# A change to a kernel

A Trainium2 kernel in Tile. Each change is traced through the code before it is run; then its result is given, and at the end why.

## The inputs

From the reference program:

~~~python
D_MODEL = 1024
BATCH = 1
SEQ = 1024
DEPTH = 2
DEC_BATCH = 8
DEC_SEQ = 4
PAST_LEN = 8192
PAGE_SIZE = 128
D_MIX = D_MODEL
D_POOL = D_MIX // 4
D_CONV = D_MIX // 4
D_MLA = D_MIX - D_POOL - D_CONV
POOL_WINDOWS = (2, 4, 8, 16)
POOL_GROUPS = len(POOL_WINDOWS)
POOL_GW = D_POOL // POOL_GROUPS
POOL_MAX = max(POOL_WINDOWS)
CONV_W = 3
N_HEADS = 4
V_DIM = D_MLA // N_HEADS
NOPE = 64
ROPE = 32
Q_LORA = 256
KV_LORA = 128
ROPE_THETA = 10000.0
QBLK = 128
EPS = 1e-6
NEG = -1e30
SM_SCALE = 1.0 / math.sqrt(NOPE + ROPE)
COL_WIDTHS = (D_POOL, D_POOL, D_CONV, D_CONV, D_CONV, D_CONV, Q_LORA, KV_LORA, ROPE, D_MLA)
D_IN = sum(COL_WIDTHS)
kernel_name = "hybrid_pool_conv_mla_decoder_step"
~~~

The reference program's inputs, by name, type and shape:

~~~text
x_prompt: float32 [1, 1024, 1024]
x_sample: float32 [8, 4, 1024]
cache_latent: float32 [2, 640, 128, 128]
cache_krope: float32 [2, 640, 128, 32]
state_pool: float32 [2, 8, 15, 256]
state_conv: float32 [2, 8, 2, 256]
page_table: int32 [8, 64]
c_prompt: float32 [1, 1024]
c_sample: float32 [8, 1024]
norm_g: float32 [2, 1024]
w_ada: float32 [2, 1024, 3072]
b_ada: float32 [2, 3072]
w_in: float32 [2, 1024, 2464]
pool_w: float32 [2, 4, 64, 64]
pool_scale: float32 [2, 256]
conv_w: float32 [2, 3, 256]
q_norm_g: float32 [2, 256]
w_uq: float32 [2, 256, 384]
qn_g: float32 [2, 64]
qr_g: float32 [2, 32]
kv_norm_g: float32 [2, 128]
kr_g: float32 [2, 32]
w_uk: float32 [2, 128, 256]
kn_g: float32 [2, 64]
w_uv: float32 [2, 128, 512]
w_out: float32 [2, 1024, 1024]
~~~

## The kernel

This version passes the check below. Parts that the changes do not touch are left out, as marked.

~~~python
import math
from contextlib import ExitStack
import numpy as np
import concourse.bass as bass
import concourse.tile as tile
from concourse import mybir
F32 = mybir.dt.float32
F32R = mybir.dt.float32r
BF16 = mybir.dt.bfloat16
I32 = mybir.dt.int32
AF = mybir.ActivationFunctionType
ALU = mybir.AluOpType
AX = mybir.AxisListType
PSUM = bass.MemoryType.PSUM
DRAM = bass.MemoryType.DRAM
D = 1024
SEQ = 1024
DEPTH = 2
NB = 8
NT = 4
NS = NB * NT
TOK = NS + SEQ
PAST = 8192
PAGE = 128
NPAGES = PAST // PAGE
NPOOL = 640
NH = 4
NOPE = 64
ROPE = 32
HD = NOPE + ROPE
EPS = 1e-6
# ... lines 32 to 34 left out
QW = 416
# ... lines 36 to 39 left out
KPC = 272
ADA = [o + 2 * c + i for c in range(4) for o in (8, 0) for i in range(2)] + list(range(16, 24))
def _build(nc, tc, a, ctx):
    v, s, g, te = nc.vector, nc.scalar, nc.gpsimd, nc.tensor
    s.preload_act_table_set("natural_log_exp_and_others")
    cp = ctx.enter_context(tc.tile_pool(name="cp", bufs=1))
# ... lines 46 to 48 left out
    dp = ctx.enter_context(tc.tile_pool(name="dp", bufs=1, space=DRAM))
    def slot(name):
        return big.tile([128, 4, TOK], F32, tag="B", name=name)
    def slot_r(name):
        return big.tile([128, 4, TOK], F32R, tag="B", name=name)
    def banks(stage):
        psum.close()
        pools.append((psum.enter_context(tc.tile_pool(name=f"pp{len(pools)}", bufs=1, space=PSUM, reuse_waits="tile")),
# ... lines 57 to 59 left out
        return pp.tile([128, 2, 512], F32, tag="kp", name=name, bufs=n)
# ... lines 61 to 66 left out
    def f(ap):
        return ap.bitcast(F32)
# ... lines 69 to 71 left out
        def tile(self, shape, *_, **__):
            n = int(np.prod(shape[1:]))
            x = self.t[0:shape[0], self.o:self.o + n]
            self.o += n
            if len(shape) == 3:
                x = x.rearrange("p (a b) -> p a b", a=shape[1])
            elif len(shape) == 4:
                x = x.rearrange("p (a b c) -> p a b c", a=shape[1], b=shape[2])
            return x
    def act(out, in_, func, **k):
        s.activation(out, in_, func, **k)
    def tt(out, x, y, op, e=None):
        (e or v).tensor_tensor(out, x, y, op)
    def mul(out, x, y, e=None):
        tt(out, x, y, ALU.mult, e)
    def add(out, x, y, e=None):
        tt(out, x, y, ALU.add, e)
    def sub(out, x, y, e=None):
        tt(out, x, y, ALU.subtract, e)
    def split(h, lo, src, e=None):
        s.copy(h, src)
        sub(lo, src, f(h), e)
# ... lines 94 to 104 left out
    cT = cp.tile([128, 8, 32], F32, name="cTt")
# ... lines 106 to 108 left out
    rep16, bmask, pq4 = part["rep16"][0:16], part["bmask"], part["pq4"]
# ... lines 110 to 112 left out
    epsT = cp.tile([128, 1], F32, name="epsT")
    v.memset(epsT, EPS)
    ones = cp.tile([128, 128], F32, name="ones")
    v.memset(ones, 1.0)
    negs = cp.tile([128, 128], F32, name="negs")
    v.memset(negs, -1.0)
    ident = cp.tile([128, 128], F32, name="ident")
    v.tensor_copy(ident, part["ident"])
    bmask16 = cp.tile([128, 2, 128], BF16, name="bmask16")
    v.tensor_copy(bmask16[:, 0], ident)
# ... lines 123 to 130 stand in the diff
    v.memset(poolw, 0.0)
    mod = [cp.tile([128, 24, 9], F32, name=f"mod{l}") for l in range(DEPTH)]
    us = cp.tile([128, 2, NB, 19], F32, name="us")
    vs = cp.tile([128, 2, NB, 6], F32, name="vs")
    def turn_f(out, in_):
        te.transpose(out, in_, ident)
    def rstd(out, ms, inv_n, tmp, e=None):
        e = e or v
        t0, t1 = tmp
        act(t0, ms, AF.Ln, scale=inv_n, bias=epsT)
        act(t0, t0, AF.Exp, scale=-0.5)
        mul(out, t0, t0, e)
        v.tensor_scalar(t1, ms, -0.5 * inv_n, -0.5 * EPS, ALU.mult, ALU.add)
        mul(out, out, t1, e)
        v.scalar_tensor_tensor(out, out, 1.5, t0, ALU.add, ALU.mult)
# ... lines 146 to 152 left out
    def proj(wts, xc, name):
        ps = [(ps2(name + "a"), ps1(name + "b")) for _ in wts]
        for k in range(8):
            hi, lo = xc(k)
# ... lines 157 to 166 left out
    def proj_chunk(o, wt, xc, c, ks=range(8)):
        for k in ks:
            hi, lo = xc(k)
# ... lines 170 to 172 left out
    def mm3(out, lh, ll, rh, rl, start=True, stop=True):
        te.matmul(out, lh, rh, start=start, stop=False)
        te.matmul(out, lh, rl, start=False, stop=False)
        te.matmul(out, ll, rh, start=False, stop=stop)
    with tc.tile_pool(name="sc", bufs=1, reuse_waits="tile") as pool:
# ... lines 178 to 182 left out
    def ada_load(l, n, step=8):
        w = slot(f"wada{l}_{n}").rearrange("p a b -> p (a b)")[:, 0:4096].rearrange("p (k n) -> p k n", k=8)
        for k in range(0, 8, step):
            nc.sync.dma_start(w[:, k:k + step], a["w_ada"][l, n][:, k:k + step])
        return w
# ... lines 188 to 203 left out
    def ada_copy(ps, pool, e=None):
        mg = pool.tile([128, TOK], F32, tag="un", name="adamg", bufs=4)[:, 0:512]
# ... lines 206 to 210 left out
    class P:
        pass
    def load_gains(l):
        r = P()
        t = cp.tile([128, 192], F32, tag="rows", name="rows")
        nc.sync.dma_start(t, a["rows"][l].to_broadcast([128, 192]))
        v.tensor_scalar_mul(t[:, 0:32], t[:, 0:32], SM)
        r.qr, r.kr, r.kv = t[:, 0:32], t[:, 32:64], t[:, 64:192]
        r.g = cp.tile([128, 1], F32, tag="gcol", name="gcol")
        v.memset(r.g, 1.0)
        gk = part["gqk"][0:NOPE, 2 * l:2 * l + 2]
        v.scalar_tensor_tensor(r.g[0:NOPE], gk[:, 0:1], SM, gk[:, 1:2], ALU.mult, ALU.mult)
        r.g3 = cp.tile([128, 3], F32, tag="gcol3", name="gcol3")
        g3 = part["gqk3"][:, 6 * l:6 * l + 6]
        v.scalar_tensor_tensor(r.g3, g3[:, 0:3], SM, g3[:, 3:6], ALU.mult, ALU.mult)
        add(r.g3, r.g3, part["isrope"])
        return r
    def load_small_w(l, r, wp, pool):
        w = pool.tile([128, 8, 128], F32, tag="wraw", name="wsmall", bufs=2).rearrange("p a b -> p (a b)")
        wq = w[:, 0:768].rearrange("p (c n) -> p c n", c=2)
        nc.sync.dma_start(wq, a["w_uq"][l])
        nc.sync.dma_start(w[:, 768:1024], a["w_uk"][l])
        for c in range(2):
# ... lines 234 to 242 stand in the diff
        split(r.wuv[:, 0], r.wuv[:, 1], w)
    def mla_norm(l, r, raw, pool):
        n = 9
        ms = pool.tile([128, n, 3], F32, tag="nms", name="nms")
        rs = pool.tile([128, n, 3], F32, tag="nrs", name="nrs")
        ta = pool.tile([128, n, 3], F32, tag="nta", name="nta")
        tb = pool.tile([128, n, 3], F32, tag="ntb", name="ntb")
        for m in range(0, n, 2):
            w = min(2, n - m)
            sq = pool.tile([128, TOK], F32, tag="un", name="nsq", bufs=4)[:, 0:w * QW].rearrange("p (n c) -> p n c", n=w)
            act(sq, raw[:, m:m + w, :], AF.Square)
            for i, (c0, c1) in enumerate(((0, 256), (256, 384), (384, 416))):
                v.tensor_reduce(ms[:, m:m + w, i:i + 1], sq[:, :, c0:c1], AX.X, ALU.add)
        for i, w in enumerate((256, 128, 32)):
            v.tensor_scalar_mul(ms[:, :, i], ms[:, :, i], 1.0 / w)
        rstd(rs, ms, 1.0, (ta, tb))
        ckv, kr = raw[:, :, 256:384], raw[:, :, 384:416]
# ... lines 260 to 272 left out
    def mla_turn(raw, m, cT_):
# ... lines 274 to 276 left out
        split(cT_[:, 0], cT_[:, 1], pc[:, 0:384], v)
    def mla_tile(l, r, raw, rc, m, pool, qk, cT_, nxt, vout=None):
        q, k = qk
        mul(k[:, :, NOPE:HD], raw[:, m, 384:416].unsqueeze(1).to_broadcast([128, NH, ROPE]),
            ones[:, 0:32].unsqueeze(1).to_broadcast([128, NH, ROPE]), g)
        pq = psm("qps")
        for c in range(2):
            sl = slice(c * 128, (c + 1) * 128)
            mm3(pq[:, 0:384], cT_[:, 0, sl], cT_[:, 1, sl], r.wuq[:, 0, c], r.wuq[:, 1, c], c == 0, c == 1)
# ... lines 286 to 288 left out
        sq = pool.tile([128, NH, HD], F32, tag="qsq", name="qsq")
        act(sq, pqv, AF.Square, scale=rq)
        ms = pool.tile([128, 3, NH], F32, tag="qms", name="qms")
        v.tensor_reduce(ms[:, 0, :].unsqueeze(2), sq[:, :, 0:NOPE], AX.X, ALU.add)
        v.tensor_reduce(ms[:, 2, :].unsqueeze(2), sq[:, :, NOPE:HD], AX.X, ALU.add)
# ... lines 294 to 300 stand in the diff
        act(sk, pkv, AF.Square)
        if vout is not None:
            yield
            yield
            pv = psm("vps")
            mm3(pv, cT_[:, 0, sl], cT_[:, 1, sl], r.wuv[:, 0], r.wuv[:, 1])
            s.copy(vout, pv)
        rs = pool.tile([128, 3, NH], F32, tag="qrs", name="qrs")
        ta = pool.tile([128, 3, NH], F32, tag="qta", name="qta")
        tb = pool.tile([128, 3, NH], F32, tag="qtb", name="qtb")
        v.tensor_reduce(ms[:, 1, :].unsqueeze(2), sk, AX.X, ALU.add)
        v.tensor_scalar_mul(ms[:, 2, :], ms[:, 2, :], NOPE / ROPE)
        rstd(rs, ms, 1.0 / NOPE, (ta, tb))
        bc = lambda i, w: rs[:, i, :].unsqueeze(2).to_broadcast([128, NH, w])
        mul(q[:, :, 0:NOPE], q[:, :, 0:NOPE], bc(0, NOPE))
        mul(k[:, :, 0:NOPE], k[:, :, 0:NOPE], bc(1, NOPE))
        x = q[:, :, NOPE:HD]
        mul(x, x, bc(2, ROPE))
# ... lines 319 to 329 left out
        for _ in range(4):
# ... lines 331 to 333 left out
    def prompt_prep(l, r, raw, rc, pool):
        qk = qk_tiles(r, pool)
        cT_ = r.wp.tile([128, 2, 384])
# ... lines 337 to 355 left out
    S = P()
    S.R = cp.tile([128, 132], F32, name="Rnew")
    S.mn = cp.tile([128, 1], F32, name="mnew")
    def sample_prep(l, r, raw, rc, pool):
        qk = qk_tiles(r, pool)
        cT_ = r.wp.tile([128, 2, 384])
# ... lines 362 to 386 left out
        S.qa = cp.tile([128, NB, NH, NT], F32, tag="qa", name="qa")
# ... lines 388 to 393 left out
        for j in range(4):
            q = slice(32 * j, 32 * j + 32)
            for h in range(NH):
                v.tensor_copy(BD[q, :, 16 * j + 4 * h:16 * j + 4 * h + 4],
                              pt[q, h * 128:h * 128 + NS].rearrange("p (b t) -> p b t", b=NB))
        pn = psm("newsc")
        for h in range(NH):
            te.matmul(pn[32 * h:32 * h + 32, 0:NS], qkT[:, 0, h, :], qkT[:, 1, h, :], start=True, stop=True)
# ... lines 402 to 404 left out
        v.tensor_reduce(S.mn, sn, AX.X, ALU.max)
        nb = pool.tile([128, 1], F32, tag="snb", name="snb")
        v.tensor_scalar_mul(nb, S.mn, -1.0)
        act(sn, sn, AF.Exp, bias=nb, accum_out=S.R[:, 128:129])
# ... lines 409 to 411 left out
        v.tensor_copy(pT, pt[0:NS, 0:128])
        pr = psm("Rn")
        te.matmul(pr[:, 0:128], pT, raw[0:NS, 0, 256:384], start=True, stop=True)
        v.tensor_copy(S.R[:, 0:128], pr[:, 0:128])
# ... lines 416 to 505 stand in the diff
                h.rs.rearrange("p n (h o) -> p (n h) o", o=1).to_broadcast([128, 128, NT]), g)
        def addrope(h):
            add(h.sc, h.sc, h.pr)
        def colmax(h):
            h.mx = keep.tile([128, 16], F32, tag="mx", name="mx", bufs=2)
            v.tensor_reduce(h.mx.unsqueeze(2), h.sc.rearrange("p (n r) -> p r n", r=16), AX.X, ALU.max)
        def maxT(h, u):
            h.pm = (psr if u == NU - 1 else psm)("pm")
            turn_f(h.pm[0:16, 0:128], h.mx)
            v.tensor_reduce(M[:, u:u + 1], h.pm[0:16, 0:128], AX.X, ALU.max)
        def bcast(h, u):
            te.transpose(h.pm[:, 128:144], M[:, u:u + 1].to_broadcast([16, 128]), ident[0:16, 0:16])
        def expo(h, u):
            scv = h.sc.rearrange("p (n r) -> p n r", r=16)
            sub(scv, scv, h.pm[:, 128:144].unsqueeze(1).to_broadcast([128, 32, 16]))
        def expo_act(h, u):
            act(pbuf[u % 2][:, 0:512], h.sc, AF.Exp)
        def rowsum(h, u):
            v.tensor_reduce(RS[:, u % 2, :, u // 2, :].unsqueeze(3),
                            pbuf[u % 2][:, 0:512].rearrange("p (n h t) -> p h t n", h=NH, t=NT), AX.X, ALU.add)
        def pv(h, u, q):
            p = pbuf[u % 2]
            if q == 0:
# ... lines 529 to 536 stand in the diff
        ada = [(0, 4), (0, 5)] + [(1, n) for n in range(5)] if l == 0 else []
        A = P()
        def ada_step(u, q):
            c, odd = divmod(u, 2)
# ... lines 541 to 639 stand in the diff
            colmax(h)
            yield
            maxT(h, u)
            yield
            bcast(h, u)
# ... lines 645 to 650 left out
            yield
            for i in range(8):
                pv(h, u, i)
            pvend(h, u)
# ... lines 655 to 661 stand in the diff
        yield from tail
        yield
        ps = psm("R")
        rs = pool.tile([128, 276], F32, tag="Rsum", name="Rsum")
        pr, pm = [rs[:, 0:130], rs[:, 130:260]], rs[:, 260:276]
        for hf in range(2):
            o = ps[:, 130 * hf:130 * hf + 130]
            for b in range(NB):
                te.matmul(o[:, 0:128], selb[:, 28 - 4 * b:156 - 4 * b], O[:, 2 * b + hf, :],
                          start=(b == 0), stop=(b == NB - 1))
            te.matmul(o[:, 128:130], RS[:, hf].rearrange("p h b t -> p (h b t)"), ones[:, 0:2],
                      start=True, stop=True)
        te.matmul(ps[:, 260:276], rep16, M, start=True, stop=True)
        v.tensor_copy(rs, ps[:, 0:276])
        yield
        mm = pool.tile([128, 16], F32, tag="mm", name="mm")
        mul(mm, pm, bmask)
# ... lines 679 to 686 left out
        v.tensor_scalar_mul(acc, S.R[:, 0:129], wt[:, 2:3])
        for hf in range(2):
            v.scalar_tensor_tensor(acc, pr[hf][:, 0:129], wt[:, hf:hf + 1], acc, ALU.mult, ALU.add)
# ... lines 690 to 698 left out
        v.tensor_copy(aT, pt[:, 0:128])
        yield
        yield
        py = psr("yms")
# ... lines 703 to 714 stand in the diff
            SRC[h, 0] = t[0:HD, 0:2 * SEQ].rearrange("p (i t) -> p i t", i=2)
            for c in range(HD * h // 128, (HD * h + HD - 1) // 128 + 1):
                d0, d1 = max(128 * c, HD * h), min(128 * c + 128, HD * h + HD)
                nc.sync.dma_start(SRC[h, 0][d0 - HD * h:d1 - HD * h], qscr[l][d0 - 128 * c:d1 - 128 * c, :, c, :])
        def load_v(h, t):
            SRC[h, 1] = t[:, 2 * SEQ:3 * SEQ].rearrange("p (k c) -> p k c", k=8)
            nc.sync.dma_start(SRC[h, 1], vscr[l][:, :, h * 128:(h + 1) * 128])
        def qk_part(h, part, e):
            if part == 0:
                QK[h] = slot_r(f"qkT{h}")
            i, c = part // 2, slice(512 * (part % 2), 512 * (part % 2) + 512)
            hi, lo, src = QK[h][0:HD, 2 * i, c], QK[h][0:HD, 2 * i + 1, c], SRC[h, 0][:, i, c]
            if e is s:
                s.copy(hi, src)
            else:
                mul(hi, src, ones[0:HD, 0:1].to_broadcast([HD, 512]), e)
            sub(lo, src, f(hi), g)
        def v_part(h, part):
            if not vrs:
                vrs.append(flat(slot_r("VR"), 4096).rearrange("p (b i k c) -> p b i k c", b=2, i=2, k=8))
            VR[h] = vr = vrs[0][:, h % 2]
            k = slice(4 * part, 4 * part + 4)
# ... lines 737 to 753 stand in the diff
            if x >= len(tiles):
                return
            h, i = tiles[x]
            qk = QK[h]
            t = st[x] = P()
# ... lines 759 to 761 left out
            qs = slice(i * 128, (i + 1) * 128)
            cuts = [(0, n)] if n <= 512 else [(0, nh), (nh, n)]
            for c, (c0, c1) in enumerate(cuts):
                last = c1 == n
                w = slice(c0, max(c1, 256))
                mm3(sp[:, c, 0:w.stop - c0], qk[0:HD, 0, qs], qk[0:HD, 1, qs], qk[0:HD, 2, w], qk[0:HD, 3, w], True, not last)
                if last:
                    te.matmul(sp[:, c, c1 - c0 - 128:c1 - c0], bmask16[:, 0], bmask16[:, 1], start=False, stop=True)
            t.sp = sp[:, 0:len(cuts), 0:nh]
        def maxi(x):
# ... lines 772 to 774 left out
            t.mx = cp.tile([128, 2], F32, tag="pmx", name="pmx", bufs=6)
# ... lines 776 to 783 left out
                t.p = pool.tile([128, SEQ], F32, tag="P", name="P", bufs=4)
# ... lines 785 to 788 left out
        def denom(x):
            mx = dgs[x] = st[x].mx
# ... lines 791 to 814 left out
        gates = []
# ... lines 816 to 821 left out
        def pv(x, half):
# ... lines 823 to 826 left out
            po = st[x].po
# ... lines 828 to 835 left out
        def gate():
            while gates:
                h, c, po = gates.pop()
                mul(mixM[:, h, c], po[:, 0:256], mixM[:, h, c])
                mul(mixM[:, h, c], po[:, 256:512], mixM[:, h, c])
        mx = {}
        def mix_split(k, c=slice(0, TOK), e=g):
            if k // 2 not in mx:
                mx[k // 2] = slot_r(f"mx{l}_{k // 2}")
            m = mx[k // 2]
            split(m[:, 2 * (k % 2), c], m[:, 2 * (k % 2) + 1, c], mixA[:, k, c] if k < 4 else mixM[:, k - 4, c], e)
        w0 = []
        halves = (slice(0, TOK // 2), slice(TOK // 2, TOK))
        MIX = {13: (0, 0), 14: (0, 1), 15: (1, 0), 16: (1, 1), 17: (4, 0), 18: (4, 1), 19: (5, 0), 20: (5, 1),
               24: (2, 0), 25: (2, 1), 26: (3, 0), 27: (3, 1)}
        kst = ExitStack()
        keep = kst.enter_context(tc.tile_pool(name=f"sk{l}", bufs=1, side="right", reuse_waits="tile"))
        with tc.tile_pool(name=f"sa{l}", bufs=1, reuse_waits="tile") as pool:
            banks("cache")
# ... lines 855 to 861 stand in the diff
            expo(0, P0)
            scores(1)
            maxi(1)
            expo(1, P0)
            next(fin)
# ... lines 867 to 874 stand in the diff
                y, hh = x % 8, x // 8
# ... lines 876 to 881 stand in the diff
                expo(x + 2, P0)
                turn_split(x, 1)
                denom(x)
                gate()
                maxi(x + 3)
                if x % 2 and x > 3:
                    next(fin, None)
                if x > 1:
                    pv(x - 1 - x % 2, x % 2)
# ... lines 891 to 903 stand in the diff
                if x in MIX:
                    mix_split(MIX[x][0], halves[MIX[x][1]])
                if x == 25:
                    nc.sync.dma_start(src[:, 0:SEQ], a["w_out"][l, 0].rearrange("p k c -> p (k c)"))
                if x == 27:
                    mixA = None
# ... lines 910 to 913 left out
            for i in range(2):
                pv(len(tiles) - 1, i)
            gate()
            mix_split(7, e=v)
# ... lines 918 to 923 stand in the diff
    CHUNKS = [slice(n * CH, (n + 1) * CH) for n in range(3)]
    def sumsq(acc, x, k, pool):
        q = pool.tile([128, TOK], F32, tag="un", name="sqk", bufs=4) if k else acc
        act(q, x, AF.Square)
        if k:
            add(acc, acc, q, g if k < 6 else v)
    def sumsq_first(acc, xT, pool):
        ps = ms_tiles((ps1("ms0"), ps1("ms1"), ps2("ms2")[:, 0]))
        new = lambda: pool.tile([128, TOK], F32, tag="un", name="sqk", bufs=4)
        for k in range(6):
            q = acc if k == 1 else new()
            act(q, xT(k), AF.Square)
# ... lines 936 to 938 left out
            elif k % 2 == 0:
# ... lines 940 to 954 left out
    def norm_x(ps, acc, pool, then):
        rsx = pool.tile([128, TOK], F32, tag="un", name="rsx", bufs=4)
        ta = pool.tile([128, TOK], F32, tag="un", name="rta", bufs=4)
        def step(i, j):
            c = CHUNKS[i]
            t0, t2 = ta[:, c], acc[:, c]
# ... lines 961 to 971 left out
    def h_fused(l, xT, hT, k, rsx, c, e=None):
# ... lines 973 to 975 left out
        hi, lo = hT[k // 2][:, 2 * (k % 2), c], hT[k // 2][:, 2 * (k % 2) + 1, c]
        m = 4 * (k // 2) + k % 2
        A, Sh = mod[l][:, m, :], mod[l][:, m + 2, :]
# ... lines 979 to 992 left out
    def h_chunk(l, xT, hT, k, c):
# ... lines 994 to 997 left out
        A, Sh = mod[l][:, m, :], mod[l][:, m + 2, :]
# ... lines 999 to 1005 left out
    def h_low(xT, hT, k, cuts):
        hi, lo = hT[k // 2][:, 2 * (k % 2)], hT[k // 2][:, 2 * (k % 2) + 1]
# ... lines 1008 to 1040 left out
        for p, dst in ps:
# ... lines 1042 to 1051 left out
    def branch_a(l, i, hc, wts, mixA, pool):
        cv = vecs[l]
        u = pool.tile([128, TOK], F32, tag="un", name="u", bufs=4)
        for p, dst in proj1(wts(f"u{i}"), hc, "u"):
# ... lines 1056 to 1065 left out
        bufs = [(sa, ss[:, 0]), (sb, ss[:, 1])]
        cur = (u, U)
        w = 1
        lo, hi = slice(0, 64), slice(64, 128)
# ... lines 1070 to 1091 left out
        for p, dst in pieces(pa, pb):
# ... lines 1093 to 1096 left out
        for p, dst in proj1(wts(f"hc{i}"), hc, "hc"):
            s.copy(dst(vv), p)
        for p, dst in proj1(wts(f"cg{i}"), hc, "cg"):
# ... lines 1100 to 1118 left out
        for p, dst in proj1(wts(f"bg{i}"), hc, "bg"):
# ... lines 1120 to 1123 left out
    def weight_pools(l):
        st = ExitStack()
        return (st, st.enter_context(tc.tile_pool(name=f"wp{l}", bufs=1, reuse_waits="tile")),
                st.enter_context(tc.tile_pool(name=f"un{l}", bufs=1, reuse_waits="tile")))
# ... lines 1128 to 1130 left out
    for l in range(DEPTH):
# ... lines 1132 to 1138 left out
        with tc.manual_schedule():
            if l == 0:
# ... lines 1141 to 1144 left out
                wada = {0: ada_load(0, 0, 4)}
# ... lines 1146 to 1150 left out
            else:
# ... lines 1152 to 1157 left out
                ms = lambda i, x, start=True, stop=True: te.matmul(ps[i], negs, x[:, CHUNKS[i]], start=start, stop=stop)
# ... lines 1159 to 1173 left out
                gates = last = mx = w0 = wt = xo = None
# ... lines 1175 to 1179 left out
                mg = {3: ada_copy(gp, up, v)}
# ... lines 1181 to 1188 left out
            if l == 0:
                mg = {}
                keep_warm(4)
                mg[0] = ada_begin(0, 0, wada.pop(0), up, psr("adaps"))
                ada_end(0, 0, mg.pop(0), psm("adapt"))
                keep_warm(10)
                zmw = [split_w(w, wpool) for w in zmr]
                zmr = None
                wqr = {i: load_wq(l, wpool, i) for i in range(2)}
# ... lines 1198 to 1203 stand in the diff
                for j, i in parts:
                    pa, pb = zmp[j]
                    for n in chunks:
                        o, c = (pa[:, 0, 0:CH], pa[:, 1, 0:CH], pb[:, 0:CH])[n], CHUNKS[n]
                        te.matmul(o, zmw[j][:, i // 2, k, :], (lo if i == 1 else hi)[:, c],
                                  start=(k == 0 and i == 0), stop=(k == 7 and i == 1))
            fused = (0, 1, 2, 3, 5) if l else (1,)
            def scale(ks):
                for k in ks:
                    if k not in fused:
                        c = CHUNKS[2] if l and k in EARLY else slice(0, TOK)
                        mul(xT(k)[:, c], xT(k)[:, c], rsx[:, c], g)
# ... lines 1216 to 1229 left out
            for n in range(4):
# ... lines 1231 to 1249 left out
                if n == 0:
# ... lines 1251 to 1257 left out
                    else:
                        hi = ((0, 0), (1, 0), (0, 2), (1, 2))
# ... lines 1260 to 1279 left out
            mixM = slot("mixM")
# ... lines 1281 to 1283 left out
            for m in range(9):
                c0 = 0 if m == 0 else NS + 128 * (m - 1)
                ps = (psr, psm)[m]("rawps") if m < 2 else ps2("rawps")[:, 0, :]
                for k in range(8):
                    hi, lo = hc(k)
# ... lines 1289 to 1294 left out
            if l == 0:
                for i in range(DEPTH):
                    v.tensor_scalar(idx[i], ptr_i, 4.0, pq4[:, i:i + 1], ALU.mult, ALU.add)
# ... lines 1298 to 1300 left out
        for i in range(2):
            for j in range(2):
                q = slice(64 * j, 64 * j + 64)
# ... lines 1304 to 1309 left out
        def preps():
            yield from sample_prep(l, r, raw, rc, up)
            yield from prompt_prep(l, r, raw, rc, up)
        background.append(preps())
# ... lines 1314 to 1329 stand in the diff
        xos = []
        wst, wpool, up = weight_pools(l + 1)
        mc = lambda k: (mx[k // 2][:, 2 * (k % 2)], mx[k // 2][:, 2 * (k % 2) + 1])
        for j in range(8):
            for i in range(j, min(j + 2, 8)) if j == 6 else [j] * (j < 7):
                xo = up.tile([128, TOK], F32, tag="un", name="xo", bufs=4)
                nc.sync.dma_start(xo, a["xT"][:, i, :] if l == 0 else xscr[:, i, :])
                xos.append(xo)
            xo = xos.pop(0)
            wt = w0[:, 1] if j == 7 else load_w(a["w_out"][l, j], wpool) if j else w0[:, 0]
            if j == 1:
                split(w0[:, 1, 0], w0[:, 1, 1], load_raw(a["w_out"][l, 7], wpool), g)
            if l + 1 < DEPTH:
                if j % 4 == 0:
                    xn.append(slot(f"xn{l}_{j}"))
# ... lines 1345 to 1370 left out
            def end(i, final=l + 1 == DEPTH):
# ... lines 1372 to 1378 left out
                if i == 0:
                    last.sq = up.tile([128, TOK], F32, tag="un", name="sqk", bufs=4)
# ... lines 1381 to 1394 left out
def _consts():
# ... lines 1396 to 1406 left out
    c["dmask"] = np.where(np.arange(128)[None, :] <= np.arange(128)[:, None], 0.0, NEG).astype(f32)
    r = np.arange(128) % NS
    k = np.arange(NS)
    ok = (r[:, None] // NT == k[None, :] // NT) & (k[None, :] % NT <= r[:, None] % NT)
    c["nmask"] = np.where(ok, 0.0, NEG).astype(f32)
    sel = np.zeros((128, 156), f32)
    rep = np.zeros((16, 128), f32)
# ... lines 1414 to 1418 left out
    c["selb"], c["rep16"] = sel, np.concatenate([rep, np.zeros((112, 128), f32)])
    c["bmask"] = (r[:, None] // NT == np.arange(2 * NB)[None, :] // 2).astype(f32)
    rc = np.zeros((128, 2, 16), f32)
    for i in range(2):
        for j in range(2):
# ... lines 1424 to 1430 stand in the diff
    x = np.concatenate([i["x_sample"].reshape(NS, D), i["x_prompt"].reshape(SEQ, D)], axis=0)
    col = lambda w: w.reshape(8, 128, w.shape[1]).transpose(1, 0, 2)
    d["xT"] = col(x.T)
    d["cT"] = col(np.concatenate([i["c_prompt"], i["c_sample"]], axis=0).T)
    vec, rows = [], []
    for l in range(DEPTH):
        t = lambda n: i[n][l].reshape(-1, 128).T
        vec.append(np.concatenate([t("norm_g"), t("b_ada")[:, ADA], t("pool_scale"), t("conv_w"), t("q_norm_g")], axis=1))
        rows.append(np.concatenate([i[n][l] for n in ("qr_g", "kr_g", "kv_norm_g")])[None])
    d["rows"] = np.stack(rows)
    c = _consts()
    gqk = np.concatenate([np.stack([i["qn_g"][l], i["kn_g"][l]], axis=1) for l in range(DEPTH)], axis=1)
    c["gqk"] = np.concatenate([gqk, np.zeros((128 - NOPE, 2 * DEPTH), np.float32)])
    rows = lambda x: np.tile(np.concatenate([x, np.zeros(ROPE, np.float32)]), NH).reshape(3, 128).T
    c["gqk3"] = np.concatenate([rows(i[n][l]) for l in range(DEPTH) for n in ("qn_g", "kn_g")], axis=1)
    d["vec"], c["cT"] = np.concatenate(vec, axis=1), d.pop("cT")
    d["cpt"] = np.concatenate([c[n].reshape(128, -1) for n in CPT], axis=1)
    d["cpk"] = np.concatenate([c[n].reshape(128, -1) for n in CPK], axis=1)
    w = i["w_ada"].reshape(DEPTH, 8, 128, 24, 128)[:, :, :, ADA]
    d["w_ada"] = w.reshape(DEPTH, 8, 128, 6, 512).transpose(0, 3, 2, 1, 4)
    w = i["w_in"].reshape(DEPTH, 8, 128, -1)
    cols = [COL0[c[:2] if c[0] != "u" else "u"] + 128 * int(c[-1]) for c in COLT]
    d["w_in"] = np.stack([w[..., c:c + 128].transpose(0, 2, 1, 3) for c in cols], axis=1)
    d["w_q"] = w[..., 1536:1536 + QW].reshape(DEPTH, 8, 128, 4, 104).transpose(0, 3, 2, 1, 4)
    d["w_uq"] = i["w_uq"].reshape(DEPTH, 2, 128, NH * HD).transpose(0, 2, 1, 3)
    d["w_uk"] = i["w_uk"]
    d["w_ukT"] = i["w_uk"].reshape(DEPTH, 128, NH, NOPE).transpose(0, 3, 2, 1)
    d["w_uv"] = i["w_uv"]
    d["w_out"] = i["w_out"].reshape(DEPTH, 8, 128, 8, 128).transpose(0, 3, 2, 1, 4)
# ... lines 1460 to 1471 stand in the diff
    "newlat": (DEPTH, TOK, 128),
    "newkr": (DEPTH, TOK, ROPE),
    "newpool": (DEPTH, 2, 128, 15 * (1 + NB)),
    "newconv": (DEPTH, 2, 128, 2 * (1 + NB)),
}
# ... lines 1477 to 1484 left out
def kernel(**inputs):
    import concourse.bacc as bacc
    from concourse.bass_utils import run_bass_kernel_spmd
    i = {n: np.asarray(x) for n, x in inputs.items()}
# ... lines 1489 to 1493 left out
    lat, kr = r["out_newlat"], r["out_newkr"]
# ... lines 1495 to 1498 left out
    cp, cs = state(r["out_newconv"], 2)
# ... lines 1500 to 1507 left out
~~~

## The check

Each version is built for the chip and then run in the instruction-level simulator with its race detector on. The run must end, and the outputs must be finite and agree with the reference within bounds. A version can fail by a data race, a semaphore race, a deadlock, NaN or inf, wrong values, a read of memory that it has not written, or a refusal by the build. The simulator fills memory that was never written with NaN and refuses most reads of bytes that still belong to an earlier tile. Tile gives a tile its slot at its first write; tiles of one tag take their slots in the order in which the code first writes them, while other ready work may be reordered; a deadlock over slots is found when the kernel is built.

## Change 1, to the kernel above

~~~diff
--- before.py
+++ after.py
@@ -123,8 +123,8 @@
     v.tensor_copy(bmask16[:, 1], part["dmask"])
     ptr_i = cp.tile([128, 2 * NB], I32, name="ptr")
     idx = [cp.tile([128, 2 * NB], I32, name=f"idx{l}") for l in range(DEPTH)]
-    WKR = cp.tile([128, 2, 256], F32R, name="WKR")
-    WK = [cp.tile([128, KPC], F32, name=f"WK{i}") for i in range(2)]
+    pgt = cp.tile([1, 2 * NB * 32], I32, name="pgt")
+    WUK = cp.tile([128, 2, KPC], F32R, name="WUK")
     BD = cp.tile([128, NB, 64], F32, name="BD")
     v.memset(BD, 0.0)
     poolw = cp.tile([128, 2, 128], F32, name="poolw")
@@ -234,9 +234,7 @@
             v.tensor_scalar_mul(wq[:, c, :], wq[:, c, :], vecs[l][:, 40 + c:41 + c])
         r.wuq = wp.tile([128, 2, 2, 384])
         split(r.wuq[:, 0], r.wuq[:, 1], wq)
-        split(WKR[:, 0], WKR[:, 1], w[:, 768:1024])
-        for i in range(2):
-            v.tensor_copy(WK[i][:, 0:256], w[:, 768:1024])
+        split(WUK[:, 0, 0:256], WUK[:, 1, 0:256], w[:, 768:1024])
         w = pool.tile([128, 8, 128], F32, tag="wraw", name="wuvraw", bufs=2).rearrange("p a b -> p (a b)")[:, 0:512]
         nc.sync.dma_start(w, a["w_uv"][l])
         r.wuv = wp.tile([128, 2, 512])
@@ -294,7 +292,7 @@
         yield
         pk = psr("kps")
         sl = slice(256, 384)
-        mm3(pk[:, 0:256], cT_[:, 0, sl], cT_[:, 1, sl], WKR[:, 0], WKR[:, 1])
+        mm3(pk[:, 0:256], cT_[:, 0, sl], cT_[:, 1, sl], WUK[:, 0, 0:256], WUK[:, 1, 0:256])
         pkv = pk[:, 0:256].rearrange("p (h d) -> p h d", h=NH)
         s.copy(k[:, :, 0:NOPE], pkv)
         sk = pool.tile([128, NH, HD], F32, tag="qsq", name="ksq")[:, :, 0:NOPE]
@@ -416,90 +414,120 @@
         yield
     NU = 2 * NB
     NSTEP = 8
+    NTAU = NU * NSTEP
+    THREE = (1, 3, 5, 7)
+    AHEAD, CAST = 5, 3
     def sample_attn(l, keep, pool, warm):
         O = keep.tile([128, NU, 128], F32, tag="O", name="O")
         RS = keep.tile([128, 2, NH, NB, NT], F32, tag="RS", name="RS")
         M = keep.tile([16, NU], F32, tag="M", name="M")
         pbuf = [keep.tile([128, 528], F32, tag=f"p{i}", name=f"p{i}") for i in range(2)]
+        WK = [pool.tile([128, KPC], F32, tag=f"WK{i}", name=f"WK{i}") for i in range(2)]
+        WKR = [WUK, pool.tile([128, 2, KPC], F32R, tag="WKR", name="WKR")]
         H = {}
-        krs, halves = [], []
-        def rows(u, dst, src):
-            off = bass.IndirectOffsetOnAxis(ap=idx[l][:, u:u + 1], axis=0)
-            g.indirect_dma_start(out=dst, out_offset=None, in_=a[src], in_offset=off)
-        def gather_c(u):
-            if u < NU:
-                h = H[u] = P()
-                h.b = u // 2
-                h.latc = flat(slot(f"latc{l}_{u}"), 4096)
-                rows(u, h.latc, "latc")
-        def gather_n(u):
+        krs, sums = [], []
+        numbers = []
+        def pages(tau):
+            if tau >= NTAU:
+                return
+            u, q = divmod(tau, NSTEP)
+            if q == 0:
+                H[u] = P()
+                H[u].b, H[u].pg = u // 2, []
             h = H[u]
-            h.lat = flat(slot(f"lat{l}_{u}"), 4096)
-            rows(u, h.lat, "lat")
+            if q % 4 == 0:
+                h.pg.append(flat(slot(f"pg{l}_{u}_{q}"), 4096).rearrange("p (n x) -> p n x", n=16))
+            if q % 2 == 0:
+                _, values = nc.values_load_multi_w_load_instructions(
+                    pgt[0:1, 4 * tau:4 * tau + 8], engines=[mybir.EngineType.SP], min_val=0, max_val=NPOOL - 1,
+                    skip_runtime_bounds_check_because="entries of the page table are numbers of pages of the pool")
+                numbers[:] = values
+            for i in range(4):
+                nc.sync.dma_start(h.pg[q // 4][:, 4 * (q % 4) + i, :],
+                                  a["pages"][l][bass.ds(numbers.pop(0), 1)].rearrange("o p x -> p (o x)"))
         def gather_kr(u):
             if u < NU:
                 if not krs:
                     krs.append(slot("krs"))
-                H[u].kr = krs[0][:, u % 4, 0:1024]
-                rows(u, H[u].kr, "kr")
+                H[u].kr = krs[0][:, u % 2, 0:1024]
+                off = bass.IndirectOffsetOnAxis(ap=idx[l][:, u:u + 1], axis=0)
+                g.indirect_dma_start(out=H[u].kr, out_offset=None, in_=a["kr"], in_offset=off)
         def new_wk(b):
             if b < NB:
-                v.tensor_copy(WK[b % 2][:, 256:KPC], S.qa[:, b].rearrange("p h t -> p (h t)"))
-        def T(tau):
-            if tau >= NU * NSTEP:
-                return
-            h, q = H[tau // NSTEP], tau % NSTEP
-            h.lT = getattr(h, "lT", {})
-            h.lT[q] = pool.tile([128, 512], F32, tag="lT", name="lT", bufs=4)
-            v.transpose(h.lT[q], h.latc[:, 512 * q:512 * q + 512])
-            if q == NSTEP - 1:
-                h.latc = None
+                qa, w = S.qa[:, b].rearrange("p h t -> p (h t)"), WKR[b % 2]
+                v.tensor_copy(WK[b % 2][:, 256:KPC], qa)
+                split(w[:, 0, 256:KPC], w[:, 1, 256:KPC], qa)
+        def turned(h, q):
+            return h.pg[q // 4][:, 4 * (q % 4):4 * (q % 4) + 4, 0:128]
+        def cast(tau):
+            u, q = divmod(tau, NSTEP)
+            if tau < NTAU and q in THREE:
+                h = H[u]
+                h.hl = getattr(h, "hl", {})
+                hi = pool.tile([128, 4, 128], F32R, tag="hi", name="hi", bufs=3)
+                lo = pool.tile([128, 4, 128], F32R, tag="lo", name="lo", bufs=3)
+                s.copy(hi, turned(h, q))
+                sub(lo, turned(h, q), f(hi), g)
+                h.hl[q] = hi, lo
         def K(h, q, j):
             if q == 0 and j == 0:
                 h.nope = keep.tile([128, 32, NH, NT], F32, tag="nope", name="nope", bufs=3)
                 h.ms = keep.tile([128, 32, NH], F32, tag="ms", name="ms", bufs=2)
             if j == 0:
                 h.sq = pool.tile([128, 4, 256], F32, tag="sq", name="sq", bufs=3)
-            wk = WK[h.b % 2]
+            wk, wr = WK[h.b % 2], WKR[h.b % 2]
             kp = ps2("kproj")
-            lT = h.lT[q]
             for i in range(2):
                 t = 2 * j + i
-                sl = slice(t * 128, (t + 1) * 128)
-                te.matmul(kp[:, i, 0:KPC], lT[:, sl], wk, start=True, stop=True)
+                if q in THREE:
+                    hi, lo = h.hl[q]
+                    mm3(kp[:, i, 0:KPC], hi[:, t], lo[:, t], wr[:, 0], wr[:, 1])
+                else:
+                    te.matmul(kp[:, i, 0:KPC], turned(h, q)[:, t], wk, start=True, stop=True)
+            if q in THREE and j:
+                h.hl.pop(q)
             act(h.sq[:, 2 * j:2 * j + 2, :], kp[:, :, 0:256], AF.Square)
             return kp
         def nope(h, q, j, kp):
             t0 = 4 * q + 2 * j
-            s.copy(h.nope[:, t0:t0 + 2].rearrange("p n h t -> p n (h t)"), kp[:, :, 256:KPC])
-        def tree(h, q):
-            sv = h.sq.rearrange("p n (h x d) -> p (n h) x d", h=NH, x=2)
-            t32 = pool.tile([128, 16, 32], F32, tag="t32", name="t32", bufs=3)
-            add(t32, sv[:, :, 0, :], sv[:, :, 1, :], g)
-            halves.append((h, q, t32))
+            dst = h.nope[:, t0:t0 + 2].rearrange("p n h t -> p n (h t)")
+            if q in THREE:
+                s.copy(dst, kp[:, :, 256:KPC])
+            else:
+                v.tensor_copy(dst, kp[:, :, 256:KPC])
+        def add_up(h, q):
+            x = h.sq.rearrange("p n (h d) -> p (n h) d", h=NH)
+            if q not in THREE:
+                t32 = pool.tile([128, 16, 32], F32, tag="t32", name="t32", bufs=2)
+                add(t32, x[:, :, 0:32], x[:, :, 32:64], g)
+                x = t32
+            sums.append((h, q, x))
         def red():
-            h, q, t32 = halves.pop(0)
-            v.tensor_reduce(h.ms[:, 4 * q:4 * q + 4, :].rearrange("p n (h o) -> p (n h) o", o=1), t32, AX.X, ALU.add)
+            h, q, x = sums.pop(0)
+            v.tensor_reduce(h.ms[:, 4 * q:4 * q + 4, :].rearrange("p n (h o) -> p (n h) o", o=1), x, AX.X, ALU.add)
         def krT(h, c):
-            t = pool.tile([128, 512], F32, tag="krT", name="krT", bufs=2)
-            v.transpose(t, h.kr[:, 512 * c:512 * c + 512])
-            h.krT = getattr(h, "krT", []) + [t]
+            h.krT = krs[0][:, 2, 0:1024]
+            v.transpose(h.krT.rearrange("p (x t) -> p t x", x=32)[:, 16 * c:16 * c + 16],
+                        h.kr[:, 512 * c:512 * c + 512].rearrange("p (t r) -> p t r", r=ROPE))
         def rope(h, c):
             if c == 0:
                 h.pr = (psr if h is H.get(NU - 1) else psm)("ropesc")
-            for k in range(4):
-                o = 64 * (4 * c + k)
-                te.matmul(h.pr[:, o:o + 64], h.krT[c][:, 128 * k:128 * k + 128], BD[:, h.b, :], start=True, stop=True)
+            for k in range(4 * c, 4 * c + 4):
+                te.matmul(h.pr[:, 64 * k:64 * k + 64], h.krT[:, 128 * k:128 * k + 128], BD[:, h.b, :], start=True, stop=True)
         def lnexp(h):
             h.t0 = keep.tile([128, 32, NH], F32, tag="ta", name="ta", bufs=2)
+            h.rs = keep.tile([128, 32, NH], F32, tag="rs", name="rs", bufs=2)
             act(h.t0, h.ms, AF.Ln, scale=1.0 / NOPE, bias=epsT)
             act(h.t0, h.t0, AF.Exp, scale=-0.5)
-        def newton(h):
-            h.rs = keep.tile([128, 32, NH], F32, tag="rs", name="rs", bufs=2)
-            mul(h.rs, h.t0, h.t0)
-            v.tensor_scalar(h.ms, h.ms, -0.5 / NOPE, -0.5 * EPS, ALU.mult, ALU.add)
-            mul(h.rs, h.rs, h.ms)
-            v.scalar_tensor_tensor(h.rs, h.rs, 1.5, h.t0, ALU.add, ALU.mult)
+            act(h.rs, h.t0, AF.Square)
+        def newton(h, e=g):
+            e.tensor_scalar(h.ms, h.ms, -0.5 / NOPE, -0.5 * EPS, ALU.mult, ALU.add)
+            mul(h.rs, h.rs, h.ms, e)
+            if e is v:
+                v.scalar_tensor_tensor(h.rs, h.rs, 1.5, h.t0, ALU.add, ALU.mult)
+            else:
+                e.tensor_scalar_add(h.rs, h.rs, 1.5)
+                mul(h.rs, h.rs, h.t0, e)
         def scale(h):
             h.sc = h.nope.rearrange("p n h t -> p (n h t)")
             mul(h.sc.rearrange("p (n t) -> p n t", t=NT), h.nope.rearrange("p n h t -> p (n h) t"),
@@ -529,8 +557,10 @@
                 h.po = (psm if u == NU - 2 else psr)("po")
             for j in range(4):
                 t = 4 * q + j
-                te.matmul(h.po[32 * j:32 * j + 32, 0:128], p[:, 16 * t:16 * t + 32], h.lat[:, t * 128:(t + 1) * 128],
+                te.matmul(h.po[32 * j:32 * j + 32, 0:128], p[:, 16 * t:16 * t + 32], h.pg[t // 16][:, t % 16, 128:256],
                           start=(q == 0), stop=(q == 7))
+            if q == 7:
+                h.pg = None
         def pvend(h, u):
             v.tensor_copy(O[:, u, :], h.po[:, 0:128])
             H.pop(u)
@@ -541,99 +571,103 @@
             if c >= len(ada):
                 return
             if not odd:
-                if q == 3:
-                    A.w = ada_load(*ada[c])
+                if q == 0:
+                    A.w = flat(slot(f"wada{c}"), 4096).rearrange("p (k n) -> p k n", k=8)
+                nc.sync.dma_start(A.w[:, q], a["w_ada"][ada[c]][:, q])
             elif q == 4:
                 A.ps = psr("adaps")
                 ada_mm(A.w, A.ps, range(8))
                 A.w = None
             elif q == 5:
-                A.mg = pool.tile([128, 512], F32, tag="adamg", name="adamg")
+                A.mg = krs[0][:, 3, 0:512]
                 s.copy(A.mg, A.ps)
             elif q == 6:
                 ada_end(*ada[c], A.mg, psr("adapt"))
-        gather_c(0)
-        gather_c(1)
+        for tau in range(AHEAD):
+            pages(tau)
         gather_kr(0)
-        gather_kr(1)
+        add(WK[0][:, 0:256], f(WUK[:, 0, 0:256]), f(WUK[:, 1, 0:256]))
+        v.tensor_copy(WK[1][:, 0:256], WK[0][:, 0:256])
+        v.tensor_copy(WKR[1][:, :, 0:256], f(WUK[:, :, 0:256]))
         new_wk(0)
-        T(0)
-        T(1)
-        T(2)
+        for tau in range(CAST):
+            cast(tau)
         new_wk(1)
         for i in range(2):
             v.memset(pbuf[i][:, 512:528], 0.0)
-        for tau in range(NSTEP * NU):
+        for tau in range(NTAU):
             u, q = divmod(tau, NSTEP)
             h, pu = H[u], u - 1
             hp, hpp = H.get(pu), H.get(u - 2)
-            T(tau + 3)
+            pages(tau + AHEAD)
             kp = K(h, q, 0)
+            cast(tau + CAST)
             nope(h, q, 0, kp)
-            if tau > 1:
+            if q % 2 == 0 and sums:
                 red()
             if hp is not None:
                 if q < 2:
                     krT(hp, q)
-                elif q == 2:
-                    newton(hp)
+                    if q == 1:
+                        lnexp(hp)
                 elif q == 4:
                     addrope(hp)
-                elif q == 5:
-                    colmax(hp)
+                elif q == 6:
+                    maxT(hp, pu)
+                elif q == 7:
+                    bcast(hp, pu)
             kp = K(h, q, 1)
-            tree(h, q)
+            add_up(h, q)
             nope(h, q, 1, kp)
+            if q % 2:
+                red()
             if hp is not None:
                 if q == 1:
-                    lnexp(hp)
+                    newton(hp)
                 elif q in (2, 3):
                     rope(hp, q - 2)
                     if q == 2:
                         scale(hp)
-                elif q == 6:
-                    maxT(hp, pu)
+                elif q == 4:
+                    colmax(hp)
                 elif q == 7:
-                    bcast(hp, pu)
                     expo(hp, pu)
             if hpp is not None:
                 if q == 0:
                     expo_act(hpp, u - 2)
-                elif q == 3:
+                elif q == 1:
                     rowsum(hpp, u - 2)
+                elif q == 2:
                     for i in range(8):
                         pv(hpp, u - 2, i)
-                elif q == 4:
+                elif q == 3:
                     pvend(hpp, u - 2)
                     hpp = None
-            if q == 5:
-                gather_n(u)
-                gather_c(u + 2)
-            elif q == 7:
-                gather_kr(u + 2)
+            if q == 3:
+                gather_kr(u + 1)
             if u == NU - 1 and q in (4, 6):
                 krT(h, q // 2 - 2)
             ada_step(u, q)
-            if q == 4 and u % 2 == 1 and u // 2 + 2 < NB + 1 and u > 1:
+            if q == 4 and u % 2 == 1 and 1 < u < NU - 1:
                 new_wk(u // 2 + 1)
             warm(u, q)
         def tail():
             u = NU - 1
             h, hp = H[u], H[u - 1]
             red()
-            red()
-            krs.clear()
             expo_act(hp, u - 1)
             lnexp(h)
             rope(h, 0)
             rope(h, 1)
+            h.kr = h.krT = A.mg = None
+            krs.clear()
             rowsum(hp, u - 1)
             for i in range(8):
                 pv(hp, u - 1, i)
             pvend(hp, u - 1)
             hp = None
             yield
-            newton(h)
+            newton(h, v)
             scale(h)
             yield
             addrope(h)
@@ -655,7 +689,7 @@
             h = None
             yield
         return O, M, RS, tail()
-    def finish(l, sample, pool, mixM):
+    def finish(l, sample, pool, gates):
         O, M, RS, tail = sample
         wv = pool.tile([128, 512], F32, tag="wuvs", name="wuvs")
         nc.sync.dma_start(wv, a["w_uv"][l])
@@ -703,12 +737,12 @@
         for h in range(NH):
             te.matmul(py[:, h * NS:(h + 1) * NS], wv[:, h * 128:(h + 1) * 128], aT[:, h * NS:(h + 1) * NS],
                       start=True, stop=True)
+        mixM = gates()
         mul(mixM[:, :, 0:NS], py[:, 0:128].rearrange("p (h t) -> p h t", h=NH), mixM[:, :, 0:NS])
     def flat(t, n):
         return t.rearrange("p a b -> p (a b)")[:, 0:n]
-    QKQ, VQ = ((14, 6), (14, 7), (15, 1), (15, 3)), ((15, 6), (15, 7))
     QORDER = ((0, 1, 2, 3, 6, 7, 4, 5), (6, 7, 0, 1, 2, 3, 4, 5), (6, 7, 0, 1, 2, 3, 4, 5), (6, 7, 4, 5, 0, 1, 2, 3))
-    def prompt_attn(l, mixM, mixA):
+    def prompt_attn(l):
         QK, VR, SRC = {}, {}, {}
         vrs = []
         def load_qk(h, t):
@@ -737,17 +771,17 @@
             split(vr[:, 0, k], vr[:, 1, k], SRC[h, 1][:, k], g)
         first = []
         def warm(u, q):
-            if (u, q) == (13, 6):
+            if (u, q) == (14, 7):
                 first.append(slot("src0"))
                 load_qk(0, flat(first[0], 3 * SEQ))
                 load_v(0, flat(first[0], 3 * SEQ))
-            elif (u, q) in QKQ:
-                qk_part(0, QKQ.index((u, q)), s)
-            elif (u, q) in VQ:
-                v_part(0, VQ.index((u, q)))
-                if (u, q) == VQ[1]:
-                    first.clear()
-                    SRC.clear()
+            elif u == 15 and q in (3, 5, 6, 7):
+                qk_part(0, (3, 5, 6, 7).index(q), s)
+        def warm_v():
+            for i in range(2):
+                v_part(0, i)
+            first.clear()
+            SRC.clear()
         tiles = [(h, i) for h in range(NH) for i in QORDER[h]]
         st = {}
         def scores(x):
@@ -855,7 +889,8 @@
             sample = sample_attn(l, keep, pool, warm)
             banks("main")
         with tc.tile_pool(name=f"pa{l}", bufs=1, reuse_waits="tile") as pool:
-            fin = finish(l, sample, pool, mixM)
+            mixM = None
+            fin = finish(l, sample, pool, lambda: mixM)
             P0 = [flat(slot("P0"), 4 * SEQ)]
             scores(0)
             maxi(0)
@@ -867,8 +902,12 @@
             scores(2)
             maxi(2)
             src = pool.tile([128, 3 * SEQ], F32, tag="src", name="src")
+            warm_v()
             load_qk(1, src)
             load_v(1, src)
+            mixM = slot("mixM")
+            for h in range(NH):
+                nc.sync.dma_start(mixM[:, h, :], mscr[l][:, 4 + h, :])
             PTs = [flat(slot_r("PT0"), 4096), pool.tile([128, 4096], F32R, tag="PT1", name="PT1")]
             PTs = [t.rearrange("p (i k q) -> p i k q", i=2, k=8) for t in PTs]
             for x in range(len(tiles)):
@@ -876,6 +915,10 @@
                 if x == 10:
                     kst.close()
                     P0 = kst.enter_context(tc.tile_pool(name=f"pp{l}", bufs=1, side="right", reuse_waits="tile"))
+                if x == 8:
+                    mixA = slot("mixA")
+                    for i in range(4):
+                        nc.sync.dma_start(mixA[:, i, :], mscr[l][:, i, :])
                 turn(x)
                 scores(x + 3)
                 turn_split(x, 0)
@@ -891,13 +934,14 @@
                 if x % 2 == 0 or x <= 3:
                     next(fin, None)
                 if hh + 1 < NH:
-                    if y < 4:
-                        qk_part(hh + 1, y, s)
-                    elif y < 6:
-                        v_part(hh + 1, y - 4)
-                    if y == 3 and hh + 2 < NH:
+                    z = y if hh else y - 1
+                    if 0 <= z < 4:
+                        qk_part(hh + 1, z, s)
+                    elif 4 <= z < 6:
+                        v_part(hh + 1, z - 4)
+                    if z == 3 and hh + 2 < NH:
                         load_qk(hh + 2, src)
-                    if y == 5 and hh + 2 < NH:
+                    if z == 5 and hh + 2 < NH:
                         load_v(hh + 2, src)
                 elif y == 4:
                     QK.clear()
@@ -918,6 +962,7 @@
             kst.close()
         return mx, flat(w0[0], 4 * SEQ).rearrange("p (j i k c) -> p j i k c", j=2, i=2, k=8)
     xscr = dp.tile([128, 8, TOK], F32, name="xscr")
+    mscr = [dp.tile([128, 8, TOK], F32, name=f"mscr{l}") for l in range(DEPTH)]
     qscr = [dp.tile([128, 2, 3, SEQ], F32, name=f"qscr{l}") for l in range(DEPTH)]
     vscr = [dp.tile([128, 8, 512], F32, name=f"vscr{l}") for l in range(DEPTH)]
     EARLY = (4, 6)
@@ -1198,6 +1243,7 @@
                 wada[3] = ada_load(0, 3)
                 nc.sync.dma_start(cpk, a["cpk"])
                 nc.sync.dma_start(ptr_i, a["ptr"])
+                nc.sync.dma_start(pgt, a["pgt"])
             zmp = [(ps2("zma"), ps1("zmb")) for _ in range(2)]
             def zm(k, *parts, chunks=range(3)):
                 hi, lo = hc(k)
@@ -1314,16 +1360,22 @@
         mixA = slot("mixA")
         for h in range(2, NH):
             silu(proj1(zmw[h - 2], hc, "zm"), up, "zm", mixM[:, h, :])
+        for h in range(NH):
+            nc.sync.dma_start(mscr[l][:, 4 + h, :], mixM[:, h, :])
+        mixM = None
         for i in range(2):
             branch_a(l, i, hc, wts, mixA, up)
+            nc.sync.dma_start(mscr[l][:, i, :], mixA[:, i, :])
         for i in range(2):
             branch_b(l, i, hc, wts, mixA, up)
+            nc.sync.dma_start(mscr[l][:, 2 + i, :], mixA[:, 2 + i, :])
         while background:
             tick()
+        mixA = None
         r.wp = r.wuq = r.wuv = r.spare = None
         wst.close()
         with tc.manual_schedule():
-            mx, w0 = prompt_attn(l, mixM, mixA)
+            mx, w0 = prompt_attn(l)
         if l + 1 < DEPTH:
             accp, acc = open_acc(l + 1)
             gates, xn = [], []
@@ -1424,7 +1476,7 @@
             rc[64 * j:64 * j + 64, i, :] = 1.0 / np.minimum(np.arange(16) + 1, WINDOWS[i][j])
     c["rcnt"] = rc
     c["isrope"] = (np.arange(NH * HD) % HD >= NOPE).astype(f32).reshape(3, 128).T
-    c["pq4"] = (np.arange(128)[:, None] // 32 + np.arange(DEPTH)[None, :] * NPOOL * 4).astype(f32)
+    c["pq4"] = (np.arange(128)[:, None] % 4 + np.arange(DEPTH)[None, :] * NPOOL * 4).astype(f32)
     return c
 def _layout(i):
     d = {}
@@ -1460,12 +1512,12 @@
     d["pool_w"] = i["pool_w"]
     d["spool"] = i["state_pool"].reshape(DEPTH, NB, 15, 2, 128).transpose(0, 4, 3, 1, 2)
     d["sconv"] = i["state_conv"].reshape(DEPTH, NB, 2, 2, 128).transpose(0, 4, 3, 1, 2)
-    d["ptr"] = np.tile(i["page_table"].reshape(2 * NB, NPAGES // 2).T, (4, 1))
-    lat = i["cache_latent"].reshape(DEPTH, NPOOL, 32, 4, 128)
-    d["lat"] = lat.transpose(0, 1, 3, 2, 4).reshape(DEPTH * NPOOL * 4, 4096)
-    d["latc"] = lat.reshape(DEPTH, NPOOL, PAGE, 4, 32).transpose(0, 1, 3, 2, 4).reshape(DEPTH * NPOOL * 4, 4096)
-    kr = i["cache_krope"].reshape(DEPTH, NPOOL, 8, 4, 4, ROPE)
-    d["kr"] = kr.transpose(0, 1, 3, 2, 4, 5).reshape(DEPTH * NPOOL * 4, 1024)
+    table = i["page_table"].reshape(2 * NB, NPAGES // 2)
+    d["pgt"] = table.reshape(1, -1)
+    d["ptr"] = np.repeat(table.reshape(2 * NB, 8, 4).transpose(2, 1, 0).reshape(32, 2 * NB), 4, axis=0)
+    lat = i["cache_latent"]
+    d["pages"] = np.concatenate([lat.transpose(0, 1, 3, 2), lat], axis=3)
+    d["kr"] = i["cache_krope"].reshape(DEPTH * NPOOL * 4, 1024)
     return d
 _OUTS = {
     "yT": (D, TOK),
~~~

### Trace

1. Hunks in order.
   - cp: `WKR`, `WK` become `pgt` [1,512] I32 and `WUK` [128,2,272] F32R.
   - `load_small_w` and `mla_tile` use `WUK[..., 0:256]`.
   - `sample_attn`: pages loaded by SP with register numbers into slots `pg`; `cast` tiles hi/lo; `WK` and `WKR[1]` in `pool`; new `krT`, `add_up`, `red` and `newton`.
   - The loop and tail are reordered, and `ada_step` loads per q.
   - `finish` takes a callable.
   - `warm` is retimed and `warm_v` added; mixM and mixA spill to `mscr`.
   - Host side: `pq4`, `pgt`, `ptr`, `pages`, `kr`.

2. Page layout. `pages` row r of a page holds 128 transposed values (channel r, all tokens), then 128 natural ones (token r, all channels). `"o p x -> p (o x)"` gives [128,256], and 16 of them fill 4096 columns. `turned(...)[:, t]` is [channel, token], a valid stationary operand. `h.pg[t // 16][:, t % 16, 128:256]` is [token, channel], which is what `pv` contracts. Scores therefore land at partition = token, n = 4q+t = page.

3. Do the rope scores agree with that order? `ptr` row p is `table[u, b, a]`, with p//4 = 8a+b, so p = 32a+4b+k holds page 4b+a. `p % 4` picks token quarter k, and a row of `kr` is 32 tokens by 32 values. The 32x32 transpose of block t puts value r of partition 32a+x at partition 32a+r, and the output view writes it at x*32+t. With x = 4b+k that is 128b+32k+t, so column group b holds the tokens in order. `rope` writes 64b, and BD offsets 16a+4h, giving 16(4b+a) = 16n. Same order as `nope`.

4. Register reads. `pgt[0:1, 4*tau:4*tau+8]` is read for even q: tau=0 gives 0..7, tau=126 gives 504..511 of 512. Each call pops four; `pages(4)` leaves four for `pages(5)`. SP issues these DMAs, and `pgt` is written by `nc.sync.dma_start(pgt, a["pgt"])` in layer 0. Values stay below 640. The lines that set input dtypes are left out.

5. Does `H[u+1]` exist for `gather_kr(u + 1)` at q=3? In that trip `pages(8u+8)` runs first and creates it. Buffer (u+1)%2 was last read by `krT(hp, 0)` and `krT(hp, 1)` at q=0,1. Row 2 of `krs` is rewritten for u=15 at q=4,6, after `rope(hp)` at q=2,3. Row 3 serves `A.mg` alone.

6. Weights. `WK[0]` is hi+lo of `WUK`, the original to within the split; `WKR[1]` copies both halves, and `new_wk` writes columns 256:272 of each. `new_wk(0)` and `new_wk(1)` come before the loop. u=3 gives b=2 into buffer 0, last used at u=1; u=13 gives b=7 and u=15 gives none. A 272-column F32R operand fits a 512-wide bank, and the tiles are written as F32R before `mm3` reads them.

7. `cast`. Before the loop tau=1 is cast; at tau=0 it is tau=3. Pages are five ahead and casts three, so the bytes precede the cast. At even tau the live casts are tau+1 and tau+3, within 3 buffers. `h.hl.pop(q)` falls at j=1, after both uses of the second half.

8. `red`. tau=0 leaves [0]; tau=1 leaves [0,1] and pops 0; tau=2 pops 1; tau=3 pops 2. At the next u, q=0 pops the old q=7, before `lnexp(hp)` at q=1. After tau=127 one entry remains, and `tail` pops once. The reduced width is 64 for q in THREE and 32 otherwise, both to [128,16,1]. One `t32` and at most two older `sq` are alive.

9. `newton` on GpSimd: `h.rs` starts as t0 squared, then times (-0.5 ms/64 - 0.5 EPS), plus 1.5, times t0. That is the old formula. All operands are in SBUF, as the Trainium skill requires, since GpSimd has no PSUM access. `scale` at q=2 comes after it.

10. PSUM. With psm: `ropesc` spans q=2..4 and `pm` q=6..7. With psr: `po` q=2..3, `adaps` q=4..5, `adapt` q=6. In the tail, unit 14's `po` uses psm and unit 15's `pr` psr. `addrope` at q=4 precedes `colmax` later in that trip. No two overlap in trace order.

11. Slots of tag B; the count is left out. Old peak: two latc, two lat, krs, ada, mixM, mixA, so at least 8. New at q=7: six pg (u-1, u, u+1), krs, ada = 8. `ada` ends at u=13, q=4, and `src0` at (14,7) takes its place: 8. At u=15, q=3 unit 13 has been used up at q=2, so `qkT0` makes 7, and `P0` 8.

12. Can `VR` in `warm_v` deadlock? The first `next(fin)` runs the tail to its first yield, past `krs.clear()` and unit 14's `pv`. Live then: pg15 twice, src0, qkT0, P0, VR = 6. `src0` goes, mixM and PT0 make 7, and `qkT1` at x=1 makes 8. At x=8 pg15 is gone: qkT0, qkT1, P0, VR, mixM, PT0, mixA, qkT2 = 8 even if qkT0 is held. P0 goes after `turn` at x=11, before `mx` at x=13.

13. Head 1 with z=y-1: QK parts at x=1..4, first read by `scores(8)` at x=5; V parts at x=5,6, before head 1's `pv`. `load_qk(2, src)` at z=3 follows part 3. `SRC.clear()` comes before `load_qk(1, src)`.

14. Spill. mixM rows go to `mscr` 4+h, mixA rows to i and 2+i, all written before the slot is dropped. Reload precedes use: mixM before the loop, mixA at x=8 against x=13. The callable `lambda: mixM` is called only after the tail. DRAM tiles are tracked, so the reload waits for completion of the store. The bodies that write mixA are left out.

15. Space. cp: -4224 and +4224 bytes. `sa` old: 8192+12288+6144+4096+2048 = 32768. New: 2176+2176+12288+12288+4096 = 33024. Growth is 256 bytes per partition; the total cannot be formed.

16. `ada_step`: each q of an even u loads slice k=q; all eight exist before `ada_mm` at odd u, q=4. Tuple indexing `[ada[c]]` equals `[l, n]`.

17. Weighing. No fault follows from the printed lines. The riskiest new access is the strided transpose into `krs` with the permuted page table, closed by `np.repeat(table.reshape(2 * NB, 8, 4).transpose(2, 1, 0)...)`, which matches BD's 16a offset. What remains is slot pressure at exactly 8 and the hidden space total. The forecast is a pass.

Verdict before the run: it passes the check (chance of passing: 77 in 100).

### Result

The version passed the check. It also gave the right result on a Trainium2 chip.

## Why change 1 passed

A near version read memory that it had not written, or went out of bounds:

~~~text
RuntimeError: Attempt to read data for sbuf tensor qkT1_8364 (id: 689) accessed memory that's potentially conflicting with
  - src0_7941 (line 51, 
~~~

From that version to this one:

~~~diff
--- before.py
+++ after.py
@@ -935,5 +935,5 @@
                     next(fin, None)
                 if hh + 1 < NH:
-                    z = y if hh else y - 2
+                    z = y if hh else y - 1
                     if 0 <= z < 4:
                         qk_part(hh + 1, z, s)
~~~

The place that the near version broke is the delayed build of head 1's `QK`. In the loop, `scores(x + 3)` stands before the `qk_part` block. At x=5 it becomes `scores(8)`, the first tile of head 1. `QORDER[1]` starts with 6, so that tile needs late query and key columns. With `z = y if hh else y - 1`, parts 0 to 3 come at x=1, 2, 3, 4, so all four stand in the code before x=5.

With `y - 2` they come at x=2, 3, 4, 5. Part 3 has i=1 and `slice(512, 1024)`, the keys' second half, and comes after `scores(8)` in the same trip. The matmuls then read key columns of `qkT1` that no earlier instruction wrote. Those bytes still belong to the slot's former tile. The message names both: the read of `qkT1` conflicts with `src0`, which is last read by `v_part` in `warm_v`. The exact instruction is cut off. In the printed code `qkT1` is read only by the `sub` in `qk_part`, behind the write of the same columns, and by `scores`, whose first use of it is `scores(8)`.

The rule comes from the task's account of the simulator and from the message: most reads of bytes that still belong to an earlier tile are refused, and this one was. Tracking orders a read only behind writes already issued in the code, so a write placed later cannot protect it.

The trace in hindsight. The forecast was right. Step 13 decided it: "QK parts at x=1..4, first read by `scores(8)` at x=5". The near run confirms that this margin is one trip. Step 12 also holds: `src0` goes before `qkT1` is first written, and the message shows `qkT1` conflicting with `src0`. Step 17 called the strided transpose riskiest, while the near run shows the one-trip margin of step 13. The pass settles the tag B pressure of steps 11 and 12, whose slot count is left out; the hidden space total of step 15; and the input types of step 4. Step 14 left the branch bodies unseen.

To carry over. When a software-pipelined producer is shifted by a trip, find the first prefetching reader, here `scores(x + 3)`, and check that the last part it needs is written earlier in code order, counting position within the trip.
